# A change to a kernel

A Trainium2 kernel in raw Bass. Each change is traced through the code before it is run; then its result is given, and at the end why.

## The inputs

From the reference program:

~~~python
D_MODEL = 1024
BATCH = 1
SEQ = 256
DEPTH = 2
N_MIXERS = 2
N_MLSTM = (DEPTH + 1) // 2
N_HGRN = DEPTH // 2
CHUNK = 64
M_HEADS = 8
M_DV = D_MODEL // M_HEADS
M_DQK = M_DV // 2
M_QK = M_HEADS * M_DQK
M_V = M_HEADS * M_DV
M_PROJ = 2 * M_QK + 2 * M_V + 2 * M_HEADS
CONV_K = 4
IGATE_CAP = 15.0
HG_EXPAND = 128
HG_HEADS = D_MODEL // HG_EXPAND
HG_DK = HG_EXPAND
HG_DV = D_MODEL // HG_HEADS
HG_PROJ = 2 * HG_HEADS * HG_DK + 2 * D_MODEL
D_FF = 2816
N_EXPERTS = 8
TOP_K = 2
D_FF_EXPERT = D_FF // 2
EPS = 1e-6
NEG = -1e30
F_FLOOR = 1e-30
DEPTH_2 = 1
MEM_LEN = 256
MOBA_HEADS = 8
MOBA_HEAD_DIM = 64
MOBA_BLOCK = 256
MOBA_TOPK = 3
FOX_HEADS = 8
FOX_HEAD_DIM = 64
MEM_HEADS = 4
MEM_HEAD_DIM = 128
Q_BLOCK = 128
ROPE_THETA = 500000.0
ROPE_FRACTION_DIV = 4
N_BRANCHES = 3
D_FF_2 = ((-((-8 * D_MODEL) // 3)) + 255) // 256 * 256
NORM_EPS = 1e-6
MOBA_WIDTH = MOBA_HEADS * MOBA_HEAD_DIM
FOX_WIDTH = FOX_HEADS * FOX_HEAD_DIM
MEM_WIDTH = MEM_HEADS * MEM_HEAD_DIM
def setup_inputs(seed=0):
    out = dict(first_inputs(seed))
    for name, value in second_inputs(seed + 1).items():
        if name != "x":
            out[name + "_2"] = value
    return out
def setup_inputs(seed=0):
    import zlib
    import numpy as np
    out = dict(_drawn_inputs(seed))
    spreads = {}
    factors = {'norm1_w': 3.685,
     'norm2_w': 2.859,
     'm_i_bias': 8.0,
     'm_conv_b': 8.0,
     'm_norm_w': 6.537,
     'h_norm_w': 4.588,
     'g_q_moba_2': 4.199,
     'g_k_moba_2': 5.651,
     'g_q_fox_2': 4.697,
     'g_k_fox_2': 4.615,
     'g_q_mem_2': 8.0,
     'g_k_mem_2': 8.0,
     'g_mem_2': 5.847,
     'b_forget_2': 32.272}
    for name, (base, spread) in spreads.items():
        noise = np.random.default_rng([zlib.crc32(name.encode()), seed]).standard_normal(out[name].shape)
        drawn = base * np.exp(spread * noise) if base else spread * noise
        out[name] = jnp.asarray(drawn.astype(out[name].dtype))
    for name, factor in factors.items():
        out[name] = (out[name] * factor).astype(out[name].dtype)
    return out
~~~

## The kernel

This version passes the check below. Parts that the changes do not touch are left out, as marked.

~~~python
from contextlib import ExitStack
import numpy as np
import concourse.bass as bass
from concourse import mybir
SEQ, D = 256, 1024
KT = D // 128
TT = SEQ // 128
M_HEADS, M_DQK, M_DV = 8, 64, 128
M_QK, M_V = M_HEADS * M_DQK, M_HEADS * M_DV
H_HEADS, H_D = 8, 128
D_FF, N_EXPERTS = 2816, 8
D_GROUP = D_FF // 2
# ... lines 13 to 20 left out
UNIT = 2048
# ... lines 22 to 24 left out
C_ID, C_CAUSAL, C_CAUSALT, C_COS, C_SIN, C_FOX, C_RANK, C_LEVEL = 0, 128, 256, 384, 400, 416, 434, 448
# ... lines 26 to 121 left out
def build(nc, t, out):
    fp, fr, bf, i32 = mybir.dt.float32, mybir.dt.float32r, mybir.dt.bfloat16, mybir.dt.int32
    ALU, ACT, AX = mybir.AluOpType, mybir.ActivationFunctionType, mybir.AxisListType
    ctx = ExitStack()
    with ctx:
# ... lines 127 to 129 left out
        def sem(name):
            return ctx.enter_context(nc.semaphore(name))
# ... lines 132 to 134 left out
        X = sb("X", [128, TT, D])
        AH = sb("AH", [128, KT, SEQ], fr)
        AL = sb("AL", [128, KT, SEQ], fr)
# ... lines 138 to 153 left out
        with ExitStack() as plain:
            AF = plain.enter_context(nc.sbuf_tensor("AF", [128, KT, SEQ], fp))
            TS = plain.enter_context(nc.sbuf_tensor("TS", [128, TT, D], fp))
            Z = plain.enter_context(nc.sbuf_tensor("Z", [128, 10240], fp))
        t_high = sb("t_high", [128, TT, D], fr)
        t_low = sb("t_low", [128, TT, D], fr)
        sb("z_front", [128, 5120])
        z_back = sb("z_back", [128, 5120], fr)
        ident = cst[:, C_ID:C_ID + 128]
        ps = ctx.enter_context(nc.psum_tensor("ps", [128, 8, 512], fp))
# ... lines 164 to 175 left out
        mm2 = col[:, 208:224].rearrange("p (w i) -> p w i", w=8)
# ... lines 177 to 190 left out
        ps_free = sem("ps_free")
# ... lines 192 to 208 left out
        l_kq, l_mm, l_free = sem("l_kq"), sem("l_mm"), [sem("l_free0"), sem("l_free1")]
        n_ts, n_high, h_ready = sem("n_ts"), sem("n_high"), sem("h_ready")
# ... lines 211 to 216 stand in the diff
        e_gather, e_high, e_in = sem("e_gather"), sem("e_high"), sem("e_in")
        e_silu, e_prod, e_tp, e_hidden = sem("e_silu"), sem("e_prod"), sem("e_tp"), sem("e_hidden")
        e_set, e_low, e_back = sem("e_set"), sem("e_low"), sem("e_back")
        e_hh, t_split, t_back = sem("e_hh"), sem("t_split"), sem("t_back")
# ... lines 221 to 255 left out
        chosen, place = tok(z_back[:, 4096:4608]), tok(z_back[:, 4608:5120])
# ... lines 257 to 270 left out
        fox_l = t_high[:, :, :].rearrange("p i n -> p (i n)").rearrange("p (h t) -> p h t", h=A_HEADS)
        fox_r = t_low[:, 0, 512:768]
        fcum_high = t_low[:, 0, 768:1024]
# ... lines 274 to 286 left out
        class Walk:
# ... lines 288 to 309 left out
            def next_pair(self):
                p, b = self.pair, self.pb
                self.pair, self.pb = p + 1, (b + 1) % 4
                return p, 2 * b
# ... lines 314 to 323 left out
        JOBS = [KT * COLS[j // 2][1] for j in range(12)] + [512 * KS[j % 3][1] for j in range(6)]
        E_COLS = [(512 * c, min(512, D_GROUP - 512 * c)) for c in range(3)]
        E_JOBS = [4 * E_COLS[j // 4][1] for j in range(12)] + JOBS[12:]
# ... lines 327 to 332 left out
        def _(sp):
# ... lines 334 to 345 left out
            def m_unit(w, wm, k0, nk, c0, n=512):
                slot = load(w, wm[:, k0:k0 + nk, c0:c0 + n], nk * n, lambda r: r.rearrange("p (k n) -> p k n", k=nk))
                u, _ = w.next_unit()
                w.free_at[slot] = (w_lo, u + 1)
# ... lines 350 to 358 left out
            def m_matrix(w, wm, c0, chunks, kts=KT):
                for c in range(chunks):
                    for k0 in range(0, kts, 4):
                        m_unit(w, wm, k0, 4, c0 + 512 * c)
# ... lines 363 to 454 left out
            sp.dma_start(out_rows[:, :, 0:512], X[:, :, 0:512]).then_inc(out_done, 16)
            for i in range(TT):
                sp.wait_ge(out_ready, i + 2)
                sp.dma_start(out_rows[:, i, 512:D], X[:, i, 512:D]).then_inc(out_done, 16)
# ... lines 459 to 467 left out
        def _(act):
# ... lines 469 to 485 left out
            act.dma_start(X[:, :, :], t["x"][0].rearrange("(i p) n -> p i n", p=128)).then_inc(x_in, 16)
# ... lines 487 to 581 left out
            def expert_input(v, n, tiles, qs=(0, 1), last=False):
                for q in qs:
                    act.wait_ge(e_gather, n + q + 1)
                    _, bank = v.next_pair()
# ... lines 586 to 590 left out
            def expert(v, e, tiles, last=False):
# ... lines 592 to 598 left out
                def output(c):
                    act.wait_ge(w_used, first + 12 + 3 * (c + 1))
                    bank = banks[12 + 2 * c]
                    act.activation(e_out_h[:, 0:tiles, 512 * c:512 * c + 512], ps[:, bank:bank + tiles, :],
                                   ACT.Copy).then_inc(e_set, 1)
# ... lines 604 to 610 left out
                for j in range(LEAD, 18 + LEAD):
                    hi(v, E_JOBS[j % 18])
# ... lines 613 to 628 left out
                    if j == 17:
                        output(0)
                    if j == 18:
                        output(1)
            def two_experts(v, e, last=False):
# ... lines 634 to 639 left out
                def output(x, c):
                    act.wait_ge(w_used, first + 18 * x + 12 + 3 * (c + 1))
                    act.activation(e_out_h[:, x, 512 * c:512 * c + 512], ps[:, banks[E_DOWN[x][c]], :], ACT.Copy)\
                       .then_inc(e_set, 1)
# ... lines 644 to 648 left out
                def next_input(q):
                    act.wait_ge(e_gather, 2 * e + 2 + q + 1)
# ... lines 651 to 654 left out
                       .then_inc(e_high, 1)
                if last:
# ... lines 657 to 662 stand in the diff
                        if j == 3 and x == 0:
                            act.wait_ge(place_tp, e + 1)
# ... lines 665 to 675 left out
                            hidden_high(x, 2)
                        if j == 17:
# ... lines 678 to 684 stand in the diff
            w = Walk()
            act.wait_ge(x_in, 16)
            act.wait_ge(cleared, 2)
            squares(X)
# ... lines 689 to 725 left out
            def values_out(c):
# ... lines 727 to 733 left out
                act.sem_inc(ps_free, 1)
# ... lines 735 to 737 left out
            def output_gate(c):
# ... lines 739 to 741 left out
                act.sem_inc(ps_free, 1)
# ... lines 743 to 925 left out
            his(w, LEAD)
            first_squares(2)
# ... lines 928 to 935 stand in the diff
            act.wait_ge(g_vec, 3)
            act.activation(mm2[:, 3, :], mm2[:, 2, :], ACT.Exp).then_inc(g_act, 1)
# ... lines 938 to 956 left out
            def memory_out(c):
# ... lines 958 to 960 left out
                act.sem_inc(ps_free, 1)
            def half_squares(c, n):
                for i in range(TT):
                    act.wait_ge(x_ready, n + i * c)
                    act.activation(flatA[:, 1024 * c + 512 * i:1024 * c + 512 * i + 512], X[:, i, 512 * c:512 * c + 512],
# ... lines 966 to 982 left out
            def block_out(j):
# ... lines 984 to 986 left out
                act.sem_inc(ps_free, 1)
            def transposed_out(n):
# ... lines 989 to 994 left out
                act.sem_inc(ps_free, 1)
# ... lines 996 to 1034 left out
            def gate(u):
# ... lines 1036 to 1040 left out
                act.sem_inc(ps_free, 1)
# ... lines 1042 to 1061 left out
        def _(pe):
            w = Walk()
            stage = [0]
            def pair(w):
                p, bank = w.next_pair()
                at_least(pe, ps_free, p - 3)
                return bank
# ... lines 1069 to 1091 left out
            def m_unit(w, bank, k0, nk, kts, sh=AH, sl=AL, s0=0, n=512, tiles=TT, t0=0, between=lambda: None,
                       by_tile=False):
                u, h = w.next_unit()
                if sh is AH:
                    input_half(k0 // 4)
                pe.wait_ge(w_lo, u + 1)
                wh = whi[:, h, 0:nk * n].rearrange("p (k n) -> p k n", k=nk)
                wl = wlo[:, h, 0:nk * n].rearrange("p (k n) -> p k n", k=nk)
                for i in range(tiles):
                    for k in range(nk):
                        kk = k0 + k
                        cut = slice(128 * (t0 + i), 128 * (t0 + i + 1))
                        ins = three(ps[:, bank + i, 0:n], sh[:, s0 + kk, cut], sl[:, s0 + kk, cut], wh[:, k, :], wl[:, k, :],
                                    kk == 0, kk == kts - 1)
                    if i == 0:
                        between()
                        if by_tile:
                            ins.then_inc(tile_used, 1)
                ins.then_inc(w_used, 1)
            def m_matrix(w, chunks, by_tile=False):
                for c in range(chunks):
                    bank = pair(w)
                    for k0 in (0, 4):
                        m_unit(w, bank, k0, 4, KT, by_tile=by_tile and c == chunks - 1 and k0 == 4)
            def keep_busy(w, n, bank=None):
                if bank is None:
                    at_least(pe, ps_free, w.pair - 3)
                    bank = 2 * w.pb
                for _ in range(n):
                    pe.matmul(ps[:, bank, 0:SEQ], ident, ones[:, :], start=True, stop=True)
# ... lines 1122 to 1147 left out
            def group(w, between=lambda: None):
# ... lines 1149 to 1154 left out
                for c in range(2):
                    bank = pair(w)
                    for k0, nk in KS:
                        if c == 0:
                            pe.wait_ge(hid_done, done + min(6, (k0 + nk + 1) // 2))
                        m_unit(w, bank, k0, nk, FT, HH, HL, by_tile=c == 1 and k0 == KS[-1][0])
                w.hidden = done + 6
            def gather(w, tiles, qs=(0, 1), bank=None):
                for q in qs:
                    bank = pair(w) if bank is None or q != qs[0] else bank
                    for k in range(4):
                        o = ps[:, bank + k // 2, SEQ * (k % 2):SEQ * (k % 2) + 128 * tiles]
                        cut = slice(512 * q + 128 * k, 512 * q + 128 * (k + 1))
                        for i in range(TT):
                            pe.matmul(o, t_high[:, i, cut], chosen[:, i, 0:128 * tiles], start=i == 0, stop=False)
                            ins = pe.matmul(o, t_low[:, i, cut], chosen[:, i, 0:128 * tiles], start=False, stop=i == TT - 1)
                    ins.then_inc(e_gather, 1)
            def memory_transposes(q, bank):
                pe.wait_ge(ts_ready, 2 * stage[0] + 1 + q)
                for k in range(4):
                    for i in range(TT):
                        ins = pe.transpose(ps[:, bank + k // 2, SEQ * (k % 2) + 128 * i:SEQ * (k % 2) + 128 * (i + 1)],
                                           TS[:, i, 512 * q + 128 * k:512 * q + 128 * (k + 1)], ident)
                ins.then_inc(e_gather, 1)
            def expert(w, e, tiles, last=False):
                def hidden_tp(bank, c):
                    pe.wait_ge(e_prod, 3 * e + c + 1)
                    for b in range(E_COLS[c][1] // 128):
                        for j in range(tiles):
                            c0 = SEQ * (b % 2) + 128 * j
                            ins = pe.transpose(ps[:, bank + b // 2, c0:c0 + 128],
                                               e_hid[:, c % 2, j, 128 * b:128 * (b + 1)], ident)
                    ins.then_inc(e_tp, 1)
                bank = pair(w)
                for i in range(TT):
                    for j in range(tiles):
                        ins = pe.transpose(ps[:, bank, SEQ * j + 128 * i:SEQ * j + 128 * (i + 1)],
                                           chosen[:, i, 128 * j:128 * (j + 1)].bitcast(fp), ident)
                ins.then_inc(place_tp, 1)
                for c, (_, n) in enumerate(E_COLS):
                    for first in (True, False):
                        bank = pair(w)
                        for k0 in (0, 4):
                            if c == 0 and first:
                                pe.wait_ge(e_in, 2 * e + k0 // 4 + 1)
                            m_unit(w, bank, k0, 4, KT, n=n, tiles=tiles)
# ... lines 1201 to 1205 left out
                else:
                    pe.wait_ge(pick_set, e + 2)
                    gather(w, tiles)
# ... lines 1209 to 1219 left out
                for k0, nk in KS:
                    pe.wait_ge(e_hidden, 3 * e + 1 + k0 // 4)
                    m_unit(w, bank, k0, nk, FT, HH, HL, tiles=tiles)
# ... lines 1223 to 1225 left out
                for k0, nk in KS:
                    if k0 == KS[-1][0]:
                        pe.wait_ge(place_set, e + 1)
# ... lines 1229 to 1236 stand in the diff
                    for b in range(E_COLS[c][1] // 128):
                        ins = pe.transpose(ps[:, bank + c // 2, 128 * b:128 * (b + 1)], e_hid[:, c % 2, x, 128 * b:128 * (b + 1)],
                                           ident)
# ... lines 1240 to 1248 left out
                for i in range(TT):
                    for x in range(2):
                        ins = pe.transpose(ps[:, bank, SEQ * x + 128 * i:SEQ * x + 128 * (i + 1)],
                                           chosen[:, i, 128 * x:128 * (x + 1)].bitcast(fp), ident)
                ins.then_inc(place_tp, 1)
                for x in range(2):
                    if x:
                        late = pair(w)
                        w.next_pair()
                    for c, (_, n) in enumerate(E_COLS):
                        gu_bank = pair(w)
                        for up in range(2):
                            for k0 in (0, 4):
                                if x == 0 and c == 0 and not up:
                                    pe.wait_ge(e_in, 2 * e + k0 // 4 + 1)
                                m_unit(w, gu_bank + up, k0, 4, KT, n=n, tiles=1, t0=x)
                                if x and c == 0 and not up and k0 == 0:
                                    put_back(late, 0, 1)
                        if c == 1:
                            hidden_tp(pair(w), x, 0)
                            w.next_pair()
# ... lines 1270 to 1275 left out
                    elif x:
                        pe.wait_ge(pick_set, e + 2)
                        gather(w, TT, (0,), gather_bank)
                    bank = pair(w)
                    for k0, nk in KS:
                        pe.wait_ge(e_hidden, 6 * e + 3 * x + 1 + k0 // 4)
                        m_unit(w, bank, k0, nk, FT, HH, HL, tiles=1, t0=x)
# ... lines 1283 to 1285 left out
                    for k0, nk in KS:
# ... lines 1287 to 1290 left out
                            if x and last:
                                memory_transposes(1, pair(w))
# ... lines 1293 to 1302 stand in the diff
            pe.transpose(ps[:, FIRST_BANK + 1, 0:8], TS[V_C:V_C + 8, 1, 0:128], cst[V_C:V_C + 8, C_ID + V_C:C_ID + V_C + 8])\
              .then_inc(c_tp, 1)
# ... lines 1305 to 1319 left out
            def first_columns(f):
                pe.wait_ge(first_copy, f + 1)
                for b in range(2):
                    ins = pe.transpose(ps[:, FIRST_BANK + f, SEQ + 128 * b:SEQ + 128 * (b + 1)],
                                       first_rows[:, SEQ * f + 128 * b:SEQ * f + 128 * (b + 1)], ident)
# ... lines 1325 to 1329 left out
            pe.transpose(ps[:, bank, 0:128], TS[:, 1, 0:128], ident)
# ... lines 1331 to 1333 left out
            keep_busy(w, 2, 2)
            first_ada(3)
            keep_busy(w, 1, 2)
# ... lines 1337 to 1342 left out
            keep_busy(w, 2)
            first_ada(6)
            keep_busy(w, 3)
            first_ada(7)
            keep_busy(w, 1)
            first_columns(1).then_inc(ada_sum, 1)
            keep_busy(w, 6)
# ... lines 1350 to 1361 left out
            m_matrix(w, 1)
# ... lines 1363 to 1369 left out
            m_matrix(w, 1)
# ... lines 1371 to 1509 left out
            def normed_transposes(c):
# ... lines 1511 to 1514 left out
                for k in range(4):
                    for i in range(TT):
                        ins = pe.transpose(ps[:, bank + k // 2, SEQ * (k % 2) + 128 * i:SEQ * (k % 2) + 128 * (i + 1)],
                                           TS[:, i, 512 * c + 128 * k:512 * c + 128 * (k + 1)], ident)
# ... lines 1519 to 1543 left out
            for u in range(16):
# ... lines 1545 to 1550 left out
                else:
                    m_unit(w, h_unit_bank(j), 4 * (u % 2), 4, KT, between=lambda: h_steps(u, 0))
# ... lines 1553 to 1556 left out
            for k0 in (0, 4):
                pe.wait_ge(h_ready, 1 + k0 // 4)
                for c in range(2):
                    if k0 == 0:
                        pe.wait_ge(u_free, 7 + c)
                    m_unit(w, out_banks[c], k0, 4, KT, HH, HL, by_tile=c == 1 and k0 == 4)
# ... lines 1563 to 1566 left out
            keep_busy(w, 4)
            new_input(whole=True)
            pe.wait_ge(late_small, 11 * 16)
            bank = pair(w)
            for i in range(TT):
                for k in range(KT):
# ... lines 1573 to 1584 stand in the diff
                if i:
                    pe.matmul(ps[:, bank, 8:16], ones[:, 0:128], lg2[:, 0, :], start=True, stop=False)
                pe.matmul(ps[:, bank, 8 * i:8 * i + 8], upto, lg2[:, i, :], start=i == 0, stop=True)
            for i in range(TT):
                ins = pe.matmul(ps[:, bank, 16:24], ones[:, 0:128], lg2[:, i, :], start=i == 0, stop=i == TT - 1)
            ins.then_inc(small_mm, 1)
            keep_busy(w, 4)
# ... lines 1592 to 1598 stand in the diff
                with pe.Fori(0, N_EXPERTS - 1) as e:
                    expert(w.after_groups(e, E_PAIRS), e, tiles)
# ... lines 1601 to 1603 left out
            with pe.Else():
                with pe.Fori(0, N_EXPERTS // 2 - 1) as e:
                    two_experts(w.after_groups(2 * e, E_PAIRS_2 // 2), e)
# ... lines 1607 to 1613 stand in the diff
                pe.wait_ge(ts_ready, 2 * stage[0] - 1 + q)
                bank = pair(w)
                for k in range(4):
                    for i in range(TT):
                        ins = pe.transpose(ps[:, bank + k // 2, SEQ * (k % 2) + 128 * i:SEQ * (k % 2) + 128 * (i + 1)],
                                           TS[:, i, 512 * q + 128 * k:512 * q + 128 * (k + 1)], ident)
                ins.then_inc(tp_done, 1)
            m_unit(w, bank, 4, 4, KT, between=lambda: mixed_transposes(0))
            mixed_transposes(1)
            keep_busy(w, 3)
            new_input()
            def qk_transposes(n):
# ... lines 1626 to 1628 left out
                for k in range(4):
                    for i in range(TT):
                        ins = pe.transpose(ps[:, bank + k // 2, SEQ * (k % 2) + 128 * i:SEQ * (k % 2) + 128 * (i + 1)],
                                           src[:, i, 128 * k:128 * (k + 1)], ident)
                ins.then_inc(tp_done, 1)
            assert w.pair == PAIR_QKV
            for j in range(7):
                bank = pair(w)
                m_unit(w, bank, 0, 4, KT)
                if j >= 2:
                    qk_transposes(j - 2)
                m_unit(w, bank, 4, 4, KT)
# ... lines 1641 to 1648 left out
            keep_busy(w, 3)
# ... lines 1650 to 1680 left out
            def prob_transposes(gh):
# ... lines 1682 to 1687 left out
                for c_in, c_out in cuts:
                    ins = pe.transpose(ps[:, bank, c_out:c_out + 128], p[:, c_in:c_in + 128], ident)
# ... lines 1690 to 1770 left out
        def _(dve):
            steps = [0]
            def link_count(n):
                dve.sem_inc(vec_step, n)
# ... lines 1775 to 1778 left out
            def both(ins, s, n):
                ins.then_inc(s, 1)
                dve.wait_ge(s, n)
            def free(w, ins):
                w.next_pair()
                ins.then_inc(ps_free, 1)
                dve.wait_ge(ps_free, w.pair)
            def bank_of(w):
                return 2 * w.pb
            def lo(w, n=UNIT):
                s, _ = w.next_raw()
                u, h = w.next_unit()
                dve.wait_ge(w_hi, u + 1)
                dve.tensor_tensor(wlo[:, h, 0:n], w.at[s][:, 0:n], whi[:, h, 0:n].bitcast(fp), ALU.subtract)\
                   .then_inc(w_lo, 1)
# ... lines 1794 to 1852 left out
            def features_low(w, scale, qs=(0, 1), frees=(1, 1)):
                for q in qs:
# ... lines 1855 to 1867 left out
                    if frees[q]:
                        dve.sem_inc(ps_free, frees[q])
# ... lines 1870 to 1872 left out
            def to_features(w, scale, shift=None, split=True):
                for q in range(2):
                    counts["tp"] += 1
                    if q:
# ... lines 1877 to 1881 left out
                        dve.sem_inc(ps_free, 1)
# ... lines 1883 to 1905 left out
                if not split:
                    dve.sem_inc(a_ready, 2)
# ... lines 1908 to 1911 left out
            def residual(w, c, used, gate=None, tile=None, s=None):
# ... lines 1913 to 1915 left out
                if tile is None:
                    dve.wait_ge(w_used, used)
                    if gate is None:
                        free(w, dve.tensor_tensor(X[:, :, cut], X[:, :, cut], ps[:, bank:bank + 2, :], ALU.add))
                        if s is not None:
                            dve.sem_inc(s, 1)
# ... lines 1922 to 1944 left out
                dve.sem_inc(ps_free, 1)
# ... lines 1946 to 1956 left out
            def evac_t(w, c, done):
# ... lines 1958 to 1964 left out
                dve.tensor_tensor(hl, hid[:, c % 2, 0:n], hh.bitcast(fp), ALU.subtract).then_inc(hid_done, 1)
# ... lines 1966 to 2034 left out
            first_features(0, 4, bank_of(w)).then_inc(a_ready, 1)
            w.next_pair()
            dve.wait_ge(a_ready, 1)
            dve.sem_inc(ps_free, 1)
# ... lines 2039 to 2042 left out
            dve.sem_inc(mod_set, 1)
# ... lines 2044 to 2046 left out
            dve.tensor_tensor(AL[:, 6:8, :], AF[:, 6:8, :], AH[:, 6:8, :].bitcast(fp), ALU.subtract).then_inc(a_ready, 1)
# ... lines 2048 to 2050 left out
            dve.sem_inc(ps_free, 2)
# ... lines 2052 to 2080 left out
            def convolve(q):
# ... lines 2082 to 2096 left out
                dve.sem_inc(conv_done, 1)
# ... lines 2098 to 2106 left out
            dve.sem_inc(ps_free, 1)
# ... lines 2108 to 2154 left out
            dve.sem_inc(heads_done, 1)
# ... lines 2156 to 2239 left out
            def heads_out(c):
# ... lines 2241 to 2245 left out
                dve.sem_inc(l_free[n % 2], 1)
# ... lines 2247 to 2259 left out
            def normed_low(c):
# ... lines 2261 to 2270 left out
                dve.sem_inc(l_free[n % 2], 1)
# ... lines 2272 to 2342 left out
            dve.sem_inc(heads_done, 1)
# ... lines 2344 to 2356 left out
            lo(w)
            out_matrix(w, first_out, 4)
            norm_scale(mod[:, 3, :], vec[:, V_NORM2 + 8:V_NORM2 + 16])
            normalise(X, True)
# ... lines 2361 to 2364 left out
            lo(w)
            dve.wait_ge(small_mm, 2)
            bank = bank_of(w)
            free(w, dve.tensor_copy(lgt, ps[:, bank, 0:16].rearrange("p (i e) -> p i e", i=TT)))
# ... lines 2369 to 2371 left out
            for which, src in ((0, lgt), (1, lg2)):
                link(dve.tensor_reduce(mm2[:, which, :], src, AX.X, ALU.max))
                link(dve.tensor_tensor(oh[:, which], src, over(mm2[:, which, :]), ALU.is_equal))
                link(dve.tensor_tensor(oh[:, which], oh[:, which], rank, ALU.mult))
                link(dve.tensor_reduce(mm2[:, 7, :], oh[:, which], AX.X, ALU.max))
                link(dve.tensor_tensor(oh[:, which], rank, over(mm2[:, 7, :]), ALU.is_equal))
                if which == 0:
# ... lines 2379 to 2393 stand in the diff
                cut = slice(e, e + 1) if isinstance(e, int) else bass.ds(e, 1)
                link(dve.tensor_copy(slot_cur[:, :, 0:1], slot_of[:, :, cut]))
                for i in range(TT):
                    ins = dve.tensor_scalar(chosen[:, i, 0:128 * tiles], numbers[:, 0:128 * tiles], slot_cur[:, i, 0:1],
                                            None, ALU.is_equal)
                ins.then_inc(pick_set, 1)
            def choose_two(e):
                link(dve.tensor_copy(slot_cur, slot_of[:, :, bass.ds(2 * e, 2)]))
                for x in range(2):
                    for i in range(TT):
                        ins = dve.tensor_scalar(chosen[:, i, 128 * x:128 * x + 128], numbers[:, 0:128], slot_cur[:, i, x:x + 1],
                                                None, ALU.is_equal)
                ins.then_inc(pick_set, 1)
            def choose_first():
                dve.tensor_copy(slot_cur[:, :, 0:1], slot_of[:, :, 0:1])
                second = slot_cur[:, :, 1:2]
                link(dve.scalar_tensor_tensor(second, slot_of[:, :, 0:1], -128.0, slot_of[:, :, 1:2], ALU.add, ALU.subtract))
                link(dve.scalar_tensor_tensor(second, second, crowd_f, slot_of[:, :, 1:2], ALU.mult, ALU.add))
                for x in range(2):
                    for i in range(TT):
                        ins = dve.tensor_scalar(chosen[:, i, 128 * x:128 * x + 128], numbers[:, 0:128], slot_cur[:, i, x:x + 1],
# ... lines 2415 to 2418 left out
            def memory_norm(j, at=(12, 13)):
# ... lines 2420 to 2432 left out
                if j in at:
                    q = at.index(j)
                    cut = slice(512 * q, 512 * q + 512)
# ... lines 2436 to 2439 left out
            def memory_low(bank, q):
                for k in range(4):
                    kk = 4 * q + k
# ... lines 2443 to 2449 stand in the diff
                link(dve.tensor_tensor(Y[:, :, cut], Y[:, :, cut], rows_, ALU.mult))
            def expert_low(v, n, tiles, last=False):
                for q in range(2):
                    dve.wait_ge(e_high, n + q + 1)
                    low, high = (a[:, 4 * q:4 * q + 4, 0:128 * tiles] for a in (AL, AH))
                    if last:
                        memory_low(bank_of(v), q)
# ... lines 2457 to 2463 stand in the diff
                def product(c):
                    dve.wait_ge(e_silu, 3 * e + c + 1)
                    dve.wait_ge(w_used, first + 4 * c + 4)
                    _, _ = v.next_pair()
                    bank = bank_of(v)
                    v.next_pair()
# ... lines 2470 to 2473 left out
                    dve.sem_inc(ps_free, 2)
                def split(c):
# ... lines 2476 to 2478 left out
                    dve.tensor_tensor(hl, features_of(bank_of(v), nb, tiles), hh.bitcast(fp), ALU.subtract)\
                       .then_inc(e_hidden, 1)
                    dve.wait_ge(e_hidden, 3 * e + c + 1)
                    v.next_pair()
                    dve.sem_inc(ps_free, 1)
                def output_low(c):
                    dve.wait_ge(e_set, 2 * e + c + 1)
                    bank = bank_of(v)
                    cut = slice(512 * c, 512 * c + 512)
                    dve.tensor_tensor(e_out_l[:, 0:tiles, cut], ps[:, bank:bank + tiles, :],
                                      e_out_h[:, 0:tiles, cut].bitcast(fp), ALU.subtract).then_inc(e_low, 1)
                    v.next_pair()
                    dve.wait_ge(e_low, 2 * e + c + 1)
                    dve.sem_inc(ps_free, 1)
                def add_back(c):
                    dve.wait_ge(e_back, 2 * e + c + 1)
                    bank = bank_of(v)
                    cut = slice(512 * c, 512 * c + 512)
# ... lines 2497 to 2499 left out
                    v.next_pair()
                    ins.then_inc(ps_free, 1)
                for j in range(LEAD, 18 + LEAD):
                    lo(v, E_JOBS[j % 18])
                    if last:
                        memory_norm(j)
                    if j == 3:
                        dve.wait_ge(place_set, e + 1)
                        v.next_pair()
                        dve.sem_inc(ps_free, 1)
# ... lines 2510 to 2525 left out
                    if j == 17:
                        output_low(0)
                    if j == 18:
                        add_back(0)
                        output_low(1)
# ... lines 2531 to 2533 left out
            def two_experts(v, e, last=False):
                first = v.unit - LEAD
                banks = [2 * ((v.pb + i) % 4) for i in range(E_PAIRS_2)]
                def product(x, c):
# ... lines 2538 to 2543 left out
                    dve.sem_inc(ps_free, 2 if (x, c) == (1, 0) else 1)
                def split(x, c):
# ... lines 2546 to 2549 left out
                    dve.tensor_tensor(hl, src, hh.bitcast(fp), ALU.subtract).then_inc(e_hidden, 1)
                    dve.wait_ge(e_hidden, 6 * e + 3 * x + c + 1)
                    if c != 1:
                        dve.sem_inc(ps_free, 2 if c == 0 else 1)
                def output_low(x, c):
                    dve.wait_ge(e_set, 4 * e + 2 * x + c + 1)
                    cut = slice(512 * c, 512 * c + 512)
# ... lines 2557 to 2563 stand in the diff
                    cut = slice(512 * c, 512 * c + 512)
                    for i in range(TT):
                        ins = dve.scalar_tensor_tensor(Y[:, i, cut], ps[:, bank + i, :], gate_cur[:, i, x:x + 1], Y[:, i, cut],
                                                       ALU.mult, ALU.add)
                    ins.then_inc(ps_free, 1)
                def next_low(q):
# ... lines 2570 to 2578 stand in the diff
                       .then_inc(e_in, 1)
                    dve.wait_ge(e_in, 2 * e + 2 + q + 1)
# ... lines 2581 to 2590 stand in the diff
                            add_back(0, 1)
                        if x == 0 and j == 3:
                            dve.wait_ge(place_set, e + 1)
                            dve.sem_inc(ps_free, 1)
# ... lines 2595 to 2609 left out
                                next_low(0)
                            split(x, 2)
                        if j == 17:
# ... lines 2613 to 2625 stand in the diff
            link(dve.tensor_tensor(mm2[:, 6, :], mm2[:, 5, :], mm2[:, 3, :], ALU.mult))
            link(dve.tensor_tensor(lgt, oh[:, 0], over(mm2[:, 5, :]), ALU.mult))
            link(dve.tensor_tensor(lg2, oh[:, 1], over(mm2[:, 6, :]), ALU.mult))
# ... lines 2629 to 2659 left out
            dve.tensor_tensor(X[:, :, 0:512], X[:, :, 0:512], Y[:, :, 0:512], ALU.add).then_inc(x_ready, 1)
            for i in range(TT):
                link(dve.tensor_tensor(Y[:, i, 512:D], Y[:, i, 512:D], GB[:, 1, 512:D], ALU.mult))
                dve.tensor_tensor(X[:, i, 512:D], X[:, i, 512:D], Y[:, i, 512:D], ALU.add).then_inc(x_ready, 1)
            dve.wait_ge(x_ready, 3)
            lo(w)
            row_scales(True)
            dve.wait_ge(late_in, 16)
            for c in range(2):
                cut = slice(512 * c, 512 * c + 512)
                for i in range(TT):
                    ins = dve.scalar_tensor_tensor(X[:, i, cut], X[:, i, cut], rs[:, i:i + 1], fwb[:, cut], ALU.mult, ALU.mult)
# ... lines 2672 to 2674 left out
            lo(w)
            normalise(X, True)
            w.next_pair(), w.next_pair()
            lo(w)
# ... lines 2679 to 2681 left out
            dve.tensor_tensor(fox_w_low, wsm[:, :, 48:88], fox_w_high.bitcast(fp), ALU.subtract).then_inc(fox_w_set, 1)
            lo(w)
            def forget_first():
                dve.wait_ge(late_small, 11 * 16)
                dve.wait_ge(small_mm, 4)
                bank = bank_of(w)
                free(w, dve.tensor_scalar(frow[:, 0, :], ps[0:40, bank, 0:SEQ], bias8[0:40, 3:4], None, ALU.add))
                both(dve.scalar_tensor_tensor(frow[:, 1, :], frow[:, 0, :], -1.0, frow[:, 0, :], ALU.mult, ALU.max), g_vec, 4)
            def forget_sums():
                dve.wait_ge(g_act, 4)
                link(dve.scalar_tensor_tensor(frow[:, 1, :], frow[:, 0, :], 0.0, frow[:, 2, :], ALU.min, ALU.subtract))
# ... lines 2693 to 2695 left out
                for r in (0, 32):
                    ins = dve.tensor_tensor(fcum[64 + r:72 + r, :], fcum[r:r + 8, :], fcum_high[r:r + 8, :].bitcast(fp),
                                            ALU.subtract)
                link(ins)
                link(dve.tensor_copy(fcum[0:40, :], fcum_high[0:40, :].bitcast(fp)))
# ... lines 2701 to 2769 left out
            def split_values(gh):
# ... lines 2771 to 2775 left out
                dve.tensor_tensor(hl, ps[:, bank, 0:SEQ], hh.bitcast(fp), ALU.subtract).then_inc(t_y, 1)
# ... lines 2777 to 2820 left out
            dve.sem_inc(ts_ready, 2)
# ... lines 2822 to 2847 left out
~~~

## The check

Each version is built for the chip and then run in the instruction-level simulator with its race detector on. The run must end, and the outputs must be finite and agree with the reference within bounds. A version can fail by a data race, a semaphore race, a deadlock, NaN or inf, wrong values, a read of memory that it has not written, or a refusal by the build. The simulator fills memory that was never written with NaN and refuses most reads of bytes that still belong to an earlier tile.

## Change 1, to the kernel above

~~~diff
--- before.py
+++ after.py
@@ -211,6 +211,7 @@
         mem_in, sum_clear, fox_w_set = sem("mem_in"), sem("sum_clear"), sem("fox_w_set")
         half_set, hn_half, mod_set = sem("half_set"), sem("hn_half"), sem("mod_set")
         head_out = sem("head_out")
+        tile_low, kv_in = sem("tile_low"), sem("kv_in")
         at_clear = sem("at_clear")
         tokens_set, crowd_set = sem("tokens_set"), sem("crowd_set")
         pick_set, place_tp, place_set = sem("pick_set"), sem("place_tp"), sem("place_set")
@@ -657,6 +658,8 @@
                     memory_load()
                 for x in range(2):
                     for j in range(LEAD, 18 + LEAD):
+                        if j == 19 and last and x:
+                            output(x, 1)
                         hi(v, E_JOBS[j % 18])
                         if last and x == 0:
                             memory_norm(j)
@@ -678,7 +681,7 @@
                             output(x, 0)
                         if j == 18 and last and x:
                             next_input(1)
-                        if j == 19:
+                        if j == 19 and not (last and x):
                             output(x, 1)
                 if not last:
                     next_input(1)
@@ -928,8 +931,8 @@
             second_squares(2)
             second_half(scl, mod[:, 2, :], split=False)
             act.dma_start(fwb, t["final_norm_w"].rearrange("(o n) -> o n", o=1).to_broadcast([128, D])).then_inc(late_in, 16)
-            act.wait_ge(t_back, TT)
             for i in range(TT):
+                act.wait_ge(t_back, i + 1)
                 bank = 2 * ((PAIR_MOE - 5 + i) % 4)
                 act.activation(t_high[:, i, :].rearrange("p (b n) -> p b n", b=2), ps[:, bank:bank + 2, :], ACT.Copy)\
                    .then_inc(t_split, 1)
@@ -1229,8 +1232,6 @@
                         put_back(back_bank, 0)
                     m_unit(w, bank, k0, nk, FT, HH, HL, tiles=tiles)
                 put_back(pair(w), 1)
-                if last:
-                    pe.wait_ge(e_in, 2 * e + 4)
             def two_experts(w, e, last=False):
                 def hidden_tp(bank, x, c):
                     pe.wait_ge(e_prod, 6 * e + 3 * x + c + 1)
@@ -1293,10 +1294,11 @@
                         m_unit(w, bank, k0, nk, FT, HH, HL, tiles=1, t0=x)
                 if not last:
                     gather(w, TT, (1,))
+                else:
+                    keep_busy(w, 5)
                 put_back(pair(w), 1, 1)
                 if last:
                     pe.sem_inc(ps_free, N_EXPERTS * E_PAIRS - N_EXPERTS // 2 * E_PAIRS_2)
-                    pe.wait_ge(e_in, 2 * e + 4)
             pe.wait_ge(cst_in, 16)
             pe.wait_ge(c_in, 16)
             bank = pair(w)
@@ -1573,12 +1575,13 @@
                     ins = pe.matmul(ps[:, bank, 8 * i:8 * i + 8], AF[:, k, 128 * i:128 * (i + 1)], wsm[:, k, 40:48],
                                     start=k == 0, stop=k == KT - 1)
             ins.then_inc(small_mm, 1)
-            for i in range(TT):
-                bank = pair(w)
-                for k in range(KT):
-                    ins = pe.transpose(ps[:, bank + k // 4, 128 * (k % 4):128 * (k % 4) + 128], AF[:, k, 128 * i:128 * (i + 1)],
-                                       ident)
-                ins.then_inc(t_back, 1)
+            back_banks = pair(w), pair(w)
+            for q, i in ((0, 0), (0, 1), (1, 0), (1, 1)):
+                for k in range(4 * q, 4 * q + 4):
+                    ins = pe.transpose(ps[:, back_banks[i] + q, 128 * (k % 4):128 * (k % 4) + 128],
+                                       AF[:, k, 128 * i:128 * (i + 1)], ident)
+                if q:
+                    ins.then_inc(t_back, 1)
             pe.wait_ge(tokens_set, 1)
             bank = pair(w)
             for i in range(TT):
@@ -1592,7 +1595,23 @@
             pe.wait_ge(crowd_set, 1)
             crowd = pe.value_load(crowded[0:1, 0:1], min_val=0, max_val=1)
             pe.wait_ge(pick_set, 1)
-            gather(w, TT)
+            gather_banks = pair(w), pair(w)
+            def gather_tile(q, k, i):
+                o = ps[:, gather_banks[q] + k // 2, SEQ * (k % 2):SEQ * (k % 2) + SEQ]
+                cut = slice(512 * q + 128 * k, 512 * q + 128 * (k + 1))
+                pe.matmul(o, t_high[:, i, cut], chosen[:, i, :], start=i == 0, stop=False)
+                return pe.matmul(o, t_low[:, i, cut], chosen[:, i, :], start=False, stop=i == TT - 1)
+            for i in range(TT):
+                if i:
+                    pe.wait_ge(tile_low, 1)
+                for q in range(2):
+                    for k in (0, 2):
+                        gather_tile(q, k, i)
+            for q in range(2):
+                for k in (1, 3):
+                    gather_tile(q, k, 0)
+                    ins = gather_tile(q, k, 1)
+                ins.then_inc(e_gather, 1)
             assert w.pair == PAIR_MOE
             keep_busy(w, 3)
             def experts(tiles):
@@ -1607,7 +1626,10 @@
                 two_experts(w.after_groups(N_EXPERTS - 2, E_PAIRS_2 // 2), N_EXPERTS // 2 - 1, True)
             w = w.after_groups(N_EXPERTS, E_PAIRS)
             stage[0] += 2
-            m_matrix(w, 1)
+            bank = pair(w)
+            for q in range(2):
+                pe.wait_ge(kv_in, q + 1)
+                m_unit(w, bank, 4 * q, 4, KT)
             bank = pair(w)
             m_unit(w, bank, 0, 4, KT)
             def mixed_transposes(q):
@@ -2379,15 +2401,19 @@
                     link(dve.scalar_tensor_tensor(lg2, oh[:, 0], -BIG, lgt, ALU.mult, ALU.add))
             both(dve.tensor_tensor(lg2, oh[:, 0], oh[:, 1], ALU.add), tokens_set, 1)
             dve.tensor_tensor(mm2[:, 2, :], mm2[:, 1, :], mm2[:, 0, :], ALU.subtract).then_inc(g_vec, 1)
-            for i in range(TT):
+            def tokens_low(i, bank):
                 dve.wait_ge(t_split, i + 1)
-                bank = bank_of(w)
-                free(w, dve.tensor_tensor(t_low[:, i, :].rearrange("p (b n) -> p b n", b=2), ps[:, bank:bank + 2, :],
-                                          t_high[:, i, :].bitcast(fp).rearrange("p (b n) -> p b n", b=2), ALU.subtract))
+                return dve.tensor_tensor(t_low[:, i, :].rearrange("p (b n) -> p b n", b=2), ps[:, bank:bank + 2, :],
+                                         t_high[:, i, :].bitcast(fp).rearrange("p (b n) -> p b n", b=2), ALU.subtract)
+            free(w, tokens_low(0, bank_of(w)))
+            second_tile = bank_of(w)
+            w.next_pair()
             dve.wait_ge(small_mm, 3)
             bank = bank_of(w)
             dve.tensor_tensor(slot_of[:, :, 0:8], ps[:, bank, 0:16].rearrange("p (i e) -> p i e", i=TT), lg2, ALU.mult)
-            free(w, dve.tensor_reduce(mm2[:, 0, 0:1], ps[:, bank, 16:24], AX.X, ALU.max))
+            w.next_pair()
+            dve.tensor_reduce(mm2[:, 0, 0:1], ps[:, bank, 16:24], AX.X, ALU.max).then_inc(ps_free, 1)
+            dve.wait_ge(ps_free, w.pair - 1)
             both(dve.tensor_scalar(crowded[:, :], mm2[:, 0, 0:1], 128.0, None, ALU.is_gt), crowd_set, 1)
             link(dve.tensor_scalar(crowd_f, mm2[:, 0, 0:1], 128.0, None, ALU.is_gt))
             def choose(e, tiles):
@@ -2443,7 +2469,7 @@
                     ins = dve.scalar_tensor_tensor(AL[:, kk, :], ps[:, bank + k // 2, SEQ * (k % 2):SEQ * (k % 2) + SEQ],
                                                    vec[:, V_GMEM + kk:V_GMEM + kk + 1], AH[:, kk, :].bitcast(fp),
                                                    ALU.mult, ALU.subtract)
-                ins.then_inc(e_in, 1)
+                ins.then_inc(kv_in, 1)
             def gated(c):
                 cut = slice(512 * c, 512 * c + 512)
                 rows_ = GB[:, 1, cut].rearrange("p (o n) -> p o n", o=1).to_broadcast([128, TT, 512])
@@ -2457,7 +2483,10 @@
                     else:
                         dve.tensor_tensor(low, features_of(bank_of(v), 4, tiles), high.bitcast(fp), ALU.subtract).then_inc(e_in, 1)
                     v.next_pair()
-                    dve.wait_ge(e_in, n + q + 1)
+                    if last:
+                        dve.wait_ge(kv_in, q + 1)
+                    else:
+                        dve.wait_ge(e_in, n + q + 1)
                     dve.sem_inc(ps_free, 1)
             def expert(v, e, tiles, last=False):
                 first = v.unit - LEAD
@@ -2557,7 +2586,7 @@
                     dve.tensor_tensor(e_out_l[:, x, cut], ps[:, banks[E_DOWN[x][c]], :], e_out_h[:, x, cut].bitcast(fp),
                                       ALU.subtract).then_inc(e_low, 1)
                     dve.wait_ge(e_low, 4 * e + 2 * x + c + 1)
-                    dve.sem_inc(ps_free, 2 if last and x and c else 1)
+                    dve.sem_inc(ps_free, 1)
                 def add_back(x, c):
                     dve.wait_ge(e_back, 4 * e + 2 * x + c + 1)
                     bank = banks[E_BACK[x][c]]
@@ -2570,9 +2599,8 @@
                     dve.wait_ge(e_high, 2 * e + 2 + q + 1)
                     if last:
                         memory_low(banks[E_GATHER[q]], q)
-                        dve.wait_ge(e_in, 2 * e + 2 + q + 1)
-                        if q == 0:
-                            dve.sem_inc(ps_free, 1)
+                        dve.wait_ge(kv_in, q + 1)
+                        dve.sem_inc(ps_free, 1)
                         return
                     low, high = (a[:, 4 * q:4 * q + 4, :] for a in (AL, AH))
                     dve.tensor_tensor(low, features_of(banks[E_GATHER[q]], 4, TT), high.bitcast(fp), ALU.subtract)\
@@ -2581,10 +2609,10 @@
                     dve.sem_inc(ps_free, 1)
                 for x in range(2):
                     for j in range(LEAD, 18 + LEAD):
+                        lo(v, E_JOBS[j % 18])
                         if last and x and j == 19:
                             gated(0)
                             add_back(1, 1)
-                        lo(v, E_JOBS[j % 18])
                         if last and x == 0:
                             memory_norm(j, (15, 16))
                         if x and j == 2:
@@ -2613,13 +2641,15 @@
                             output_low(x, 0)
                         if j == 18:
                             add_back(x, 0)
+                            output_low(x, 1)
                             if last and x:
                                 next_low(1)
-                            output_low(x, 1)
                 if not last:
                     next_low(1)
                     add_back(1, 1)
             choose_first()
+            both(tokens_low(1, second_tile), tile_low, 1)
+            dve.sem_inc(ps_free, 1)
             dve.wait_ge(g_act, 3)
             link(dve.tensor_scalar(mm2[:, 4, :], mm2[:, 3, :], 1.0, None, ALU.add))
             link(dve.reciprocal(mm2[:, 5, :], mm2[:, 4, :]))
~~~

### Trace

1. Hunks in order.
   - New semaphores `tile_low` and `kv_in`.
   - ACT, last pair of experts: `output(x, 1)` moves ahead of `hi` at j 19.
   - ACT: `t_back` is waited per tile, before `t_high[:, i]` is written.
   - PE: both end waits on `e_in` (2e+4) go, and `keep_busy(w, 5)` comes before the last `put_back`.
   - PE: the back-transposes are reordered over two pairs claimed together.
   - PE: the first gather is split by tile, with a wait on `tile_low`.
   - PE: the first matrix after the experts waits on `kv_in`.
   - DVE: the second tile's `t_low` moves behind `choose_first`, with its `ps_free` increment.
   - DVE: `memory_low` increments `kv_in`; `expert_low` and `next_low` follow it.
   - DVE: `output_low` and `next_low` increments are redistributed; `lo` precedes `gated(0)` and `add_back(1, 1)`; `output_low(x, 1)` precedes `next_low(1)`.

2. Does ACT overwrite data that PE still transposes? `AF`, `TS` and `Z` sit in an ExitStack that closes, and `t_high`, `t_low`, `z_front` and `z_back` match their sizes in order. So `t_high` lies over `AF`: `t_high[:, 0]` is 1024 words, `AF[:, 0:4]`, and `t_high[:, 1]` is `AF[:, 4:8]`. The old wait for TT covered all reads. The new PE order is (q,i) = (0,0), (0,1), (1,0), (1,1), with increments at the last two. At `t_back` 1 every read of k 0..3, for both i, has been issued; only (1,1), reading k 4..7, remains. The Trainium skill's TensorE page states that matmuls start and complete in program order, so the increment covers (0,1), and the router matmuls on `AF` too. ACT then writes k 0..3 while PE reads k 4..7. `t_back` 2 follows the last read. The reordering is exactly what makes the shorter wait sound.

3. Banks there. The pairs counted back from PAIR_MOE are: router -6, back -5 and -4, sums -3, gathers -2 and -1. ACT uses `(PAIR_MOE - 5 + i) % 4`, which matches. While ACT reads both banks of -5, PE writes the second bank of -4. No bank is shared.

4. `ps_free` around the delayed tile. DVE: `free(w, tokens_low(0, ...))` brings the count to PAIR_MOE-4. `w.next_pair()` skips -4. The reduce increments to PAIR_MOE-3, and `w.pair` is then PAIR_MOE-2, so the wait for `w.pair - 1` is PAIR_MOE-3: equal. After `tile_low`, `sem_inc` gives PAIR_MOE-2. At PAIR_MOE-3 the count therefore names -4 as free while it still holds tile 1. Can PE claim the slot of -4 early? Gather pair -2 needs PAIR_MOE-5 and takes the slot of -6; pair -1 needs PAIR_MOE-4 and takes the slot of -5, read by then. The slot of -4 is first taken by `keep_busy(w, 3)` at pair PAIR_MOE, needing PAIR_MOE-3, possibly met early. PE has passed `pe.wait_ge(tile_low, 1)` before it, and `tile_low` rises when the read of -4 completes. Closed by that wait.

5. Gather operands. For i = 0 PE reads `t_high[:, 0]`, `t_low[:, 0]` and `chosen`. `crowd_set` is raised after DVE waited on the tile 0 subtraction, and that followed `t_split` 1. `pick_set` 1 comes from the last write of `choose_first`, which fills columns 0..255, the full width now read. For i = 1, `tile_low` covers `t_low[:, 1]` and, through `t_split` 2, `t_high[:, 1]`.

6. Accumulation groups. Does a start clear a partial sum? The Trainium skill's PSUM page says a first matmul clears the bits of its whole 2 KiB bank. Pass i = 0 opens k 0 and 2 for q 0 and 1: banks g0, g0+1, g1, g1+1, one group each, columns 0..255. Pass i = 1 closes the same four without a start. Only then do k 1 and 3 start, in columns 256..511 of those banks, and each runs both tiles at once. A start there clears bits, not data, of a finished half. The sums survive. `e_gather` reaches 1 after bank pair g0 is finished and PE goes on to g1, so ACT reads other banks.

7. `kv_in` counts. `memory_low` runs once per q, in either branch, raising it to 1 and 2; DVE waits q+1 and PE waits q+1 before halves 0..3 and 4..7. `AH` of each half is written before `e_high`, which DVE waited for, so `kv_in` covers both operands. In the pair branch e = 3 needs `e_in` 7 and 8, in the single branch e = 7 needs 15 and 16; those come from earlier rounds, without the increments removed.

8. Pair accounting at the end of the pair branch. Before: `output_low(1, 1)` added 2 and `next_low(1)` none; now 1 and 1, the same total. DVE frees in the order D0, back 0, D1, gather 1, back 1. `keep_busy(w, 5)` takes the slot of the coming `put_back` pair p with the same threshold p-3 that `pair(w)` asks. After `output_low(1, 0)` four pairs are outstanding, D1, back 0, gather 1 and back 1, so the count is p-3 and the slot of p-4 has been read. Some allocations here are left out, but the printed order agrees.

9. With the end wait gone, can the next matrix take back 0's slot too soon? Its threshold can already be met by `add_back(1, 0)`, which reads back 0, before `output_low(1, 1)` reads D1. But `put_back(..., 1, 1)` stands before it on PE and consumes `e_out_l`; its wait, presumably on `e_low`, is in left-out lines. The old end wait fell before that read as well, since `next_low(1)` preceded `output_low(1, 1)`, so it never guarded D1. The removal loses nothing here. The following pairs need D1, gather 1 and back 1 freed, by `output_low(1, 1)`, `next_low(1)` and `add_back(1, 1)`.

10. Deadlock through the new ACT order? `output(1, 1)` waits for the last down unit, whose weights were prepared by job 17. DVE at j 18: `lo`, `output_low(1, 0)` already past, `add_back`, then `output_low(1, 1)` waits for `e_set`. ACT reaches it after `hi(18)` and `next_input(1)`, which need PE's memory transposes issued within the down loop. ACT then does `hi(19)`, and DVE `lo(19)` follows `next_low(1)`. `add_back(1, 1)` waits on PE's `put_back`, which needs `e_low`, already given. No cycle appears. Moving `lo` ahead of `gated(0)` only brings weights earlier; `gated(0)` still follows `add_back(1, 0)`.

11. Weighing. The riskiest access is the early write of `t_high[:, 0]` over `AF[:, 0:4]`; it is closed by the q-major transposes with the `t_back` increment on q = 1. The out-of-order `ps_free` count is closed by `tile_low`. Residual doubt is in the left-out lines of the pair branch. The forecast is a pass.

Verdict before the run: it passes the check (chance of passing: 84 in 100).

### Result

The version passed the check. It also gave the right result on a Trainium2 chip.

## Why change 1 passed

A near version failed with a data race:

~~~text
RaceCondition: Single-core race (core 0)
WRITE(t_high) without proper synchronization with prior op READ(AF) which is PE instruction #3206, but this WRITE is only synchronized with PE instructions through #3205.
Prior Instruction I-5998 :  PE Matmult wait:S[ps_free]>=43 out=[dt.float32@ps_set+2048:[[4096, 128], [1, 128]]] in=[dt.float32@cst_set:[[1472, 128], [1, 128]], dt.float32@AF_set+128:[[2048, 128], [1, 128]]] start_tensor_calc=True stop_tensor_calc=True is_transpose=True tile_size=(128, 128) tile_position=(0, 0) 
[cut]
~~~

From that version to this one:

~~~diff
--- before.py
+++ after.py
@@ -1576,10 +1576,11 @@
                                     start=k == 0, stop=k == KT - 1)
             ins.then_inc(small_mm, 1)
-            for i in range(TT):
-                bank = pair(w)
-                for k in range(KT):
-                    ins = pe.transpose(ps[:, bank + k // 4, 128 * (k % 4):128 * (k % 4) + 128], AF[:, k, 128 * i:128 * (i + 1)],
-                                       ident)
-                ins.then_inc(t_back, 1)
+            back_banks = pair(w), pair(w)
+            for q, i in ((0, 0), (0, 1), (1, 0), (1, 1)):
+                for k in range(4 * q, 4 * q + 4):
+                    ins = pe.transpose(ps[:, back_banks[i] + q, 128 * (k % 4):128 * (k % 4) + 128],
+                                       AF[:, k, 128 * i:128 * (i + 1)], ident)
+                if q:
+                    ins.then_inc(t_back, 1)
             pe.wait_ge(tokens_set, 1)
             bank = pair(w)
@@ -1596,15 +1597,20 @@
             pe.wait_ge(pick_set, 1)
             gather_banks = pair(w), pair(w)
+            def gather_tile(q, k, i):
+                o = ps[:, gather_banks[q] + k // 2, SEQ * (k % 2):SEQ * (k % 2) + SEQ]
+                cut = slice(512 * q + 128 * k, 512 * q + 128 * (k + 1))
+                pe.matmul(o, t_high[:, i, cut], chosen[:, i, :], start=i == 0, stop=False)
+                return pe.matmul(o, t_low[:, i, cut], chosen[:, i, :], start=False, stop=i == TT - 1)
             for i in range(TT):
                 if i:
                     pe.wait_ge(tile_low, 1)
                 for q in range(2):
-                    for k in range(4):
-                        o = ps[:, gather_banks[q] + k // 2, SEQ * (k % 2):SEQ * (k % 2) + SEQ]
-                        cut = slice(512 * q + 128 * k, 512 * q + 128 * (k + 1))
-                        pe.matmul(o, t_high[:, i, cut], chosen[:, i, :], start=i == 0, stop=False)
-                        ins = pe.matmul(o, t_low[:, i, cut], chosen[:, i, :], start=False, stop=i == TT - 1)
-                    if i:
-                        ins.then_inc(e_gather, 1)
+                    for k in (0, 2):
+                        gather_tile(q, k, i)
+            for q in range(2):
+                for k in (1, 3):
+                    gather_tile(q, k, 0)
+                    ins = gather_tile(q, k, 1)
+                ins.then_inc(e_gather, 1)
             assert w.pair == PAIR_MOE
             keep_busy(w, 3)
~~~

The change lets ACT write `t_high[:, i, :]` after `act.wait_ge(t_back, i + 1)` instead of after `t_back` reaches TT. By the declared sizes `t_high` lies over `AF`: tile 0, 1024 words, covers `AF[:, 0:4]`, and tile 1 covers `AF[:, 4:8]`.

The near version kept `for i in range(TT)` outside all eight k. Its first `t_back` increment came before any i = 1 transpose, so ACT could write over k 0..3 while PE still had to read them. Its message says so: the WRITE to `t_high` is ordered only through PE #3205, while #3206 reads `AF_set+128`, which is k 0, columns 128 on, i = 1.

The passing version runs `(0, 0), (0, 1), (1, 0), (1, 1)` and increments only `if q:`. At `t_back` 1 both tiles' k 0..3 are done, and the Trainium skill's TensorE page states that matmuls complete in program order. At 2 every read is done.

The gather lines differ too. In the near version, the i = 0 pass started k 1 in the same bank as the unfinished k 0; by the skill's PSUM page that clears k 0's bits, so its i = 1 sum overwrites. That this would give wrong values there is not run: the message is only the race. The new order finishes k 0 and 2 before k 1 and 3 start.

The trace in hindsight. The forecast was right. Step 2 decided it, and step 6 closed the second risk, the split accumulation groups. Step 2 derived the overlay from printed sizes; the near version's message confirms that `t_high` and `AF` share bytes. Step 9 rested on a guess, "presumably on `e_low`", in left-out lines, and steps 8 and 10 leaned on unprinted pair allocations and waits. The pass shows no race, wrong value or hang in the simulator on the path that the tested inputs take; which branch that is is not printed, so the pass may leave the pair branch not run. The chip run gave the right result for that run only.

To carry over. When a wait for all tiles becomes a wait per tile and the written buffer overlays the one being read, list which reads of those bytes precede each increment; when an accumulation is split across passes, check that no other group starts in its bank, on the 32-partition quadrants it writes, in between.
